# Layer-0 spatial gating buffers and their schedule across the engines, with the ScalarE start-up sequence reordered

A Trainium2 kernel in raw Bass, reviewed for correctness before it was run.

## The reference

~~~python
import math
import jax, jax.numpy as jnp
from jax import lax
import numpy as np
D_MODEL = 2048
BATCH = 1
SEQ = 256
DEPTH = 2
HEAD_DIM = 128
A_WIDTH = D_MODEL // 2
A_GROUPS = A_WIDTH // 128
CHUNK = 128
B_HEADS = (D_MODEL // 2) // HEAD_DIM
B_WIDTH = B_HEADS * HEAD_DIM
DILATED_PAIRS = ((128, 1), (512, 4), (2048, 16))
ATT_BLOCK = 128
C_HEADS = D_MODEL // HEAD_DIM
C_WIDTH = C_HEADS * HEAD_DIM
D_FF = 4 * D_MODEL
N_EVEN = (DEPTH + 1) // 2
N_ODD = DEPTH // 2
RMS_EPS = 1e-6
LN_EPS = 1e-5
kernel_name = "hybrid_gmlp_dilated_stickbreak_trunk"
def rmsnorm(x, g):
    xf = x.astype(jnp.float32)
    y = xf * lax.rsqrt(jnp.mean(xf * xf, axis=-1, keepdims=True) + RMS_EPS)
    return (y * g.astype(jnp.float32)).astype(x.dtype)
def layernorm(x, g, b):
    xf = x.astype(jnp.float32)
    mu = jnp.mean(xf, axis=-1, keepdims=True)
    var = jnp.mean(jnp.square(xf - mu), axis=-1, keepdims=True)
    y = (xf - mu) * lax.rsqrt(var + LN_EPS)
    return (y * g.astype(jnp.float32) + b.astype(jnp.float32)).astype(x.dtype)
def alibi_slopes(n):
    return jnp.exp2(-8.0 * (jnp.arange(n, dtype=jnp.float32) + 1.0) / n)
def spatial_gating_unit(u, v, ln_g, ln_b, w_s, b_s):
    bsz, t, _ = v.shape
    v = layernorm(v, ln_g, ln_b)
    vg = v.reshape(bsz, t // CHUNK, CHUNK, A_GROUPS, A_WIDTH // A_GROUPS)
    w = jnp.tril(w_s).astype(v.dtype)
    mixed = jnp.einsum('gij,bcjgd->bcigd', w, vg) + b_s.T.astype(v.dtype)[None, None, :, :, None]
    return u * mixed.reshape(bsz, t, A_WIDTH)
def dilated_branch(q, k, v, window, dilation, slopes):
    bsz, t, h, dh = q.shape
    blk = ATT_BLOCK
    win_sub = window // dilation
    period = dilation * blk
    tp = -(-t // period) * period
    pad = tp - t
    sub_len = tp // dilation
    nb = sub_len // blk
    def to_sub(a):
        a = jnp.pad(a, ((0, 0), (0, pad), (0, 0), (0, 0)))
        a = a.reshape(bsz, sub_len, dilation, h, dh).transpose(0, 2, 3, 1, 4)
        return a.reshape(bsz, dilation, h, nb, blk, dh)
    qs, ks, vs = to_sub(q), to_sub(k), to_sub(v)
    def with_prev(a):
        prev = jnp.concatenate([jnp.zeros_like(a[:, :, :, :1]), a[:, :, :, :-1]], axis=3)
        return jnp.concatenate([prev, a], axis=4)
    kw, vw = with_prev(ks), with_prev(vs)
    s = jnp.einsum('brhnqe,brhnke->brhnqk', qs, kw).astype(jnp.float32)
    qi = jnp.arange(blk)[:, None]
    kj = jnp.arange(2 * blk)[None, :]
    dist = qi + blk - kj
    band = (dist >= 0) & (dist <= win_sub)
    first = (jnp.arange(nb) == 0)[:, None, None] & (kj < blk)[None]
    valid = band[None] & ~first
    bias = -slopes[:, None, None] * (dist * dilation).astype(jnp.float32)[None]
    s = s + bias[None, None, :, None]
    s = jnp.where(valid[None, None, None], s, -jnp.inf)
    m = jnp.max(s, axis=-1, keepdims=True)
    p = jnp.exp(s - m)
    den = jnp.sum(p, axis=-1, keepdims=True)
    o = jnp.einsum('brhnqk,brhnke->brhnqe', p, vw.astype(jnp.float32)) / den
    lse = (m + jnp.log(den))[..., 0]
    o = o.reshape(bsz, dilation, h, sub_len, dh).transpose(0, 3, 1, 2, 4).reshape(bsz, tp, h, dh)[:, :t]
    lse = lse.reshape(bsz, dilation, h, sub_len).transpose(0, 3, 1, 2).reshape(bsz, tp, h)[:, :t]
    return o, lse
def dilated_mixture(q, k, v):
    slopes = alibi_slopes(q.shape[2])
    outs, lses = [], []
    for window, dilation in DILATED_PAIRS:
        o, lse = dilated_branch(q, k, v, window, dilation, slopes)
        outs.append(o)
        lses.append(lse)
    wts = jax.nn.softmax(jnp.stack(lses, axis=0), axis=0)
    o = jnp.sum(wts[..., None] * jnp.stack(outs, axis=0), axis=0)
    return o.astype(q.dtype)
def gmlp_dilated_layer(h, w_in, ln_g, ln_b, w_s, b_s, w_out):
    bsz, t, _ = h.shape
    z = h @ w_in
    u, va, q, k, vb = jnp.split(z, [A_WIDTH, 2 * A_WIDTH, 2 * A_WIDTH + B_WIDTH, 2 * A_WIDTH + 2 * B_WIDTH], axis=-1)
    a_out = spatial_gating_unit(jax.nn.gelu(u, approximate=False), jax.nn.gelu(va, approximate=False), ln_g, ln_b, w_s, b_s)
    q = q.reshape(bsz, t, B_HEADS, HEAD_DIM) * (HEAD_DIM ** -0.5)
    k = k.reshape(bsz, t, B_HEADS, HEAD_DIM)
    vb = vb.reshape(bsz, t, B_HEADS, HEAD_DIM)
    b_out = dilated_mixture(q, k, vb).reshape(bsz, t, B_WIDTH)
    return jnp.concatenate([a_out, b_out], axis=-1) @ w_out
def stick_breaking_attention(q, k, v):
    bsz, h, t, dh = q.shape
    nb = t // ATT_BLOCK
    qb = q.reshape(bsz, h, nb, ATT_BLOCK, dh).transpose(2, 0, 1, 3, 4)
    kpos = jnp.arange(t)
    def block(args):
        qblk, start = args
        z = jnp.einsum('bhqe,bhke->bhqk', qblk, k).astype(jnp.float32)
        qpos = start + jnp.arange(ATT_BLOCK)
        causal = kpos[None, :] < qpos[:, None]
        log_1m_beta = jnp.where(causal, jax.nn.log_sigmoid(-z), 0.0)
        rev = lax.cumsum(log_1m_beta, axis=3, reverse=True)
        excl = jnp.concatenate([rev[..., 1:], jnp.zeros_like(rev[..., :1])], axis=-1)
        a = jnp.where(causal, jnp.exp(jax.nn.log_sigmoid(z) + excl), 0.0)
        return jnp.einsum('bhqk,bhke->bhqe', a.astype(v.dtype), v)
    o = lax.map(block, (qb, jnp.arange(nb) * ATT_BLOCK))
    return o.transpose(1, 0, 3, 2, 4).reshape(bsz, t, h * dh)
def stick_breaking_layer(h, w_in, w_out):
    bsz, t, _ = h.shape
    q, k, v = jnp.split(h @ w_in, 3, axis=-1)
    def heads(a):
        return a.reshape(bsz, t, C_HEADS, HEAD_DIM).transpose(0, 2, 1, 3)
    o = stick_breaking_attention(heads(q) * (HEAD_DIM ** -0.5), heads(k), heads(v))
    return o @ w_out
def squared_relu_mlp(h, w1, w2):
    return jnp.square(jax.nn.relu(h @ w1)) @ w2
def setup_inputs(seed: int = 0) -> dict:
    key = jax.random.key(seed)
    ks = jax.random.split(key, 16)
    f32 = jnp.float32
    def nrm(k, shape, scale):
        return jax.random.normal(k, shape, f32) * scale
    def gain(k, shape):
        return 1.0 + 0.02 * jax.random.normal(k, shape, f32)
    return {
        "x": jax.random.normal(ks[0], (BATCH, SEQ, D_MODEL), f32),
        "norm_pre_mix": gain(ks[1], (DEPTH, D_MODEL)),
        "norm_post_mix": gain(ks[2], (DEPTH, D_MODEL)),
        "norm_pre_ffn": gain(ks[3], (DEPTH, D_MODEL)),
        "norm_post_ffn": gain(ks[4], (DEPTH, D_MODEL)),
        "ab_w_in": nrm(ks[5], (N_EVEN, D_MODEL, 2 * A_WIDTH + 3 * B_WIDTH), D_MODEL ** -0.5),
        "sgu_ln_g": gain(ks[6], (N_EVEN, A_WIDTH)),
        "sgu_ln_b": nrm(ks[7], (N_EVEN, A_WIDTH), 0.02),
        "sgu_w": nrm(ks[8], (N_EVEN, A_GROUPS, CHUNK, CHUNK), CHUNK ** -0.5),
        "sgu_b": 1.0 + nrm(ks[9], (N_EVEN, A_GROUPS, CHUNK), 0.1),
        "ab_w_out": nrm(ks[10], (N_EVEN, A_WIDTH + B_WIDTH, D_MODEL), (A_WIDTH + B_WIDTH) ** -0.5),
        "sb_w_in": nrm(ks[11], (N_ODD, D_MODEL, 3 * C_WIDTH), D_MODEL ** -0.5),
        "sb_w_out": nrm(ks[12], (N_ODD, C_WIDTH, D_MODEL), C_WIDTH ** -0.5),
        "ffn_w1": nrm(ks[13], (DEPTH, D_MODEL, D_FF), D_MODEL ** -0.5),
        "ffn_w2": nrm(ks[14], (DEPTH, D_FF, D_MODEL), D_FF ** -0.5),
    }
def reference(x, norm_pre_mix, norm_post_mix, norm_pre_ffn, norm_post_ffn,
              ab_w_in, sgu_ln_g, sgu_ln_b, sgu_w, sgu_b, ab_w_out,
              sb_w_in, sb_w_out, ffn_w1, ffn_w2):
    for layer in range(DEPTH):
        h = rmsnorm(x, norm_pre_mix[layer])
        i = layer // 2
        if layer % 2 == 0:
            y = gmlp_dilated_layer(h, ab_w_in[i], sgu_ln_g[i], sgu_ln_b[i], sgu_w[i], sgu_b[i], ab_w_out[i])
        else:
            y = stick_breaking_layer(h, sb_w_in[i], sb_w_out[i])
        x = x + rmsnorm(y, norm_post_mix[layer])
        h = rmsnorm(x, norm_pre_ffn[layer])
        y = squared_relu_mlp(h, ffn_w1[layer], ffn_w2[layer])
        x = x + rmsnorm(y, norm_post_ffn[layer])
    return x
_drawn_inputs = setup_inputs
def setup_inputs(seed=0):
    import zlib
    import numpy as np
    out = dict(_drawn_inputs(seed))
    spreads = {}
    factors = {'norm_post_mix': 2.941,
     'norm_pre_ffn': 3.245,
     'norm_post_ffn': 10.363,
     'sgu_ln_g': 6.931,
     'sgu_ln_b': 7.124}
    for name, (base, spread) in spreads.items():
        noise = np.random.default_rng([zlib.crc32(name.encode()), seed]).standard_normal(out[name].shape)
        drawn = base * np.exp(spread * noise) if base else spread * noise
        out[name] = __import__('jax').numpy.asarray(drawn.astype(out[name].dtype))
    for name, factor in factors.items():
        out[name] = (out[name] * factor).astype(out[name].dtype)
    return out
~~~

## The kernel before

This version passed the check below.

Parts that the change does not touch are left out, as marked.

~~~python
from contextlib import ExitStack
import numpy as np
import concourse.bass as bass
from concourse import mybir
F32 = mybir.dt.float32
F32R = mybir.dt.float32r
ALU = mybir.AluOpType
ACT = mybir.ActivationFunctionType
AX = mybir.AxisListType
P = 128
T = 256
TB = T // P
D = 2048
KT = D // P
NC = 512
TICKS = KT // 2
QUARTERS = 4
RING = 4
A_W = D // 2
GROUPS = A_W // P
LAYERS = 2
DFF = 4 * D
FGROUPS = DFF // D
HG = 4
L0_HEADS = 8
L1_GROUPS = 4
SCALE = float(P) ** -0.5
RMS_EPS = 1e-6
LN_EPS = 1e-5
TRI = 3 * P
FAR = 1e30
ROW_HALVES = [(b, slice(h * D // 2, (h + 1) * D // 2)) for b in range(TB) for h in range(2)]
WARM_UP = 8
X_PARTS = 4
U_IN0, U_OUT0, U_FFN0, U_IN1, U_OUT1, U_FFN1, UNITS = 0, 10, 14, 46, 58, 62, 94
OUT_ORDER = ([(u, s) for u in range(3) for s in range(6)] + [(u, s) for u in range(3) for s in (6, 7)]
             + [(3, s) for s in range(8)])
OUT_BUF = [0, 1, 2, 0]
OUT_POST = {20: 0, 22: 1, 24: 2}
# ... lines 40 to 51 left out
def trunk_kernel(nc, x_in, pre_mix, post_mix, pre_ffn, post_ffn, ab_w_in, ln_g, ln_b, sgu_w, sgu_b,
                 ab_w_out, sb_w_in, sb_w_out, ffn_w1, ffn_w2, shapes, out):
    ctx = ExitStack()
    with ctx:
        def sb(name, shape, dt=F32):
            return ctx.enter_context(nc.sbuf_tensor(name, shape, dt))
        def sem(name):
            return ctx.enter_context(nc.semaphore(name))
        x_sb = sb("x_sb", [P, TB, D])
        y_sb = sb("y_sb", [P, TB, D])
        act_hi = sb("act_hi", [P, KT, T], F32R)
        act_lo = sb("act_lo", [P, KT, T], F32R)
        hid_hi = sb("hid_hi", [P, KT, T], F32R)
        hid_lo = sb("hid_lo", [P, KT, T], F32R)
        w_raw = sb("w_raw", [P, QUARTERS, 4, NC])
        w_hi = sb("w_hi", [P, RING, 2, NC], F32R)
        w_lo = sb("w_lo", [P, RING, 2, NC], F32R)
        gpost = sb("gpost", [P, D])
        cst = sb("cst", [P, 3 * TRI + 3 * P])
        gpre = sb("gpre", [P, 4 * KT])
        qT = sb("qT", [P, HG, T])
        kT = sb("kT", [P, HG, T])
        v_sb = sb("v_sb", [P, TB, NC])
        sgu_wT = sb("sgu_wT", [P, GROUPS, P])
        sgu_bb = sb("sgu_bb", [P, GROUPS, P])
        zs = sb("zs", [P, HG, TRI])
        tmp = sb("tmp", [P, HG, TRI])
        ssy = sb("ssy", [P, TB, 4])
        ssx = sb("ssx", [P, TB, 2])
        rst = sb("rst", [P, 10])
        neg_half = sb("neg_half", [P, 2])
        warm = sb("warm", [P, 2])
        rs_bc = sb("rs_bc", [P, T])
        bn = sb("bn", [P, TB, 2, 6])
        bna = sb("bna", [P, TB, 2])
        mx = sb("mx", [P, 2, HG])
        den = sb("den", [P, 2, HG])
        rden = sb("rden", [P, 2, HG])
        ps = ctx.enter_context(nc.psum_tensor("ps", [P, 8, 512], F32))
        ident, suffix, minus_ones = (cst[:, i * P:(i + 1) * P] for i in range(3))
        far_c, count_c, mask_c = (cst[:, 3 * P + i * TRI:3 * P + (i + 1) * TRI] for i in range(3))
        va_n = y_sb[:, 0, :].rearrange("p (b c) -> p b c", b=TB)
        uT = y_sb[:, 1, :].rearrange("p (f t) -> p f t", t=T)
        sgu_nat = v_sb[:, :, :].rearrange("p b (g j) -> p (b g) j", j=P)
        gain_rows = tmp[0:4 * KT, HG - 1, 0:P]
        relu_t, sq_t = qT, kT
        junk = tmp[:, 0:HG, :].rearrange("p h c -> p (h c)")
        junk_x = zs[:, 0:HG, :].rearrange("p h c -> p (h c)")
        rs_rep = junk[:, 0:T].rearrange("p (b j) -> p b j", b=TB)
        rs_tiles = rs_bc[:, :].unsqueeze(1).broadcast_to([P, HG, T])
        lng_b, lnb_b = gpost[:, 0:A_W], gpost[:, A_W:D]
        def bank2(b):
            return ps[:, 2 * b:2 * b + 2, :]
        def bank2_tiles(b):
            return bank2(b).rearrange("p b (f t) -> p (b f) t", t=T)
        s_x = [sem(f"s_x{i}") for i in range(3)]
        s_id = sem("s_id")
        s_cst = sem("s_cst")
        s_ones = sem("s_ones")
        s_row0 = sem("s_row0")
        s_rows = sem("s_rows")
        s_sguw = sem("s_sguw")
        s_sgub = sem("s_sgub")
        raw_landed = [sem(f"raw_landed{i}") for i in range(QUARTERS)]
        s_w0 = sem("s_w0")
        s_gp = sem("s_gp")
        s_out = sem("s_out")
        hi_ready = sem("hi_ready")
        lo_ready = sem("lo_ready")
        pe_ticks = sem("pe_ticks")
        s_block0 = sem("s_block0")
        post_done = sem("post_done")
        act_post = sem("act_post")
        s_tril = sem("s_tril")
        s_half = sem("s_half")
        s_warm = sem("s_warm")
        s_mean = sem("s_mean")
        s_pow = sem("s_pow")
        s_prepT = sem("s_prepT")
        s_prep = sem("s_prep")
        s_ssx = sem("s_ssx")
        s_ssy = sem("s_ssy")
        s_yg = sem("s_yg")
        s_ysum = sem("s_ysum")
        s_yl = sem("s_yl")
        s_xupd = sem("s_xupd")
        s_dve = sem("s_dve")
        s_rep = sem("s_rep")
        s_rt = sem("s_rt")
        s_tr = sem("s_tr")
        s_ehi = sem("s_ehi")
        s_elo = sem("s_elo")
        s_y0 = sem("s_y0")
        f_relu, f_sq, f_hi = sem("f_relu"), sem("f_sq"), sem("f_hi")
        s_ln = sem("s_ln")
        s_mix, s_gate, s_ghi, s_glo = sem("s_mix"), sem("s_gate"), sem("s_ghi"), sem("s_glo")
        s_sgt = sem("s_sgt")
        s_sc = sem("s_sc")
        s_zs = sem("s_zs")
        s_sm = sem("s_sm")
        s_ex = sem("s_ex")
# ... lines 153 to 165 left out
        def _(sp):
            def load_quarter(u, q, w, k0, col):
                if not (isinstance(u, int) and u == 0):
                    sp.wait_ge(lo_ready, 8 * u + (2 * q - 6))
                src = w[bass.ds(k0 + 4 * P * q, 4 * P), bass.ds(col, NC)].rearrange("(k p) n -> p k n", p=P)
# ... lines 171 to 242 left out
        def _(pool):
            nc.gpsimd.memset(rs_bc[:, :], 0.0).then_inc(s_warm, 1)
            nc.gpsimd.memset(neg_half[:, :], -0.5).then_inc(s_half, 1)
            pool.wait_ge(s_half, 1)
            done = 0
            def power(cols):
                nonlocal done
                done += 1
                pool.wait_ge(s_mean, done)
                nc.gpsimd.tensor_tensor(rst[:, cols], rst[:, cols], neg_half[:, 0:cols.stop - cols.start], ALU.pow
                                        ).then_inc(s_pow, 1)
            rs_y0, rs_y1, rs_x, rs_ln = slice(2, 3), slice(3, 4), slice(6, 8), slice(8, 10)
            power(rs_x)
            pool.wait_ge(s_sguw, 16)
            nc.gpsimd.affine_select(out=sgu_nat, in_=sgu_nat, compare_op=ALU.is_ge, fill=0.0, base=0,
                                    pattern=[[0, GROUPS], [-1, P]], channel_multiplier=1).then_inc(s_tril, 1)
            power(rs_ln)
            for layer in range(LAYERS):
                for cols in (rs_y0, rs_y1, rs_x):
                    power(cols)
                pool.wait_ge(s_xupd, 2 * X_PARTS * (2 * layer + 1))
                nc.gpsimd.memset(y_sb[:, :, :], 0.0).then_inc(s_y0, 1)
                for cols in (rs_y0, rs_y1, rs_x) if layer == 0 else (rs_y0, rs_y1):
                    power(cols)
        @block.scalar
        def _(act):
            def conv(u, t):
                if isinstance(u, int) and 8 * u + t == 0:
                    act.wait_ge(s_w0, 16)
                else:
                    act.wait_ge(raw_landed[t // 2], 16 * (u + 1))
                if not (isinstance(u, int) and 8 * u + t < RING):
                    act.wait_ge(pe_ticks, 8 * u + (t - RING + 1))
                h = 2 * (t % 2)
                nc.scalar.activation(w_hi[:, t % RING, :, :], w_raw[:, t // 2, h:h + 2, :], ACT.Copy
                                     ).then_inc(hi_ready, 1)
            def conv_at(u, t):
                if t < 4:
                    conv(u, t + 4)
                elif not (isinstance(u, int) and u == UNITS - 1):
                    conv(u + 1, t - 4)
            def unit(u, post, extras=None, first=1):
                for t in range(first, TICKS):
                    for f in (extras or {}).get(t, []):
                        f()
                    conv_at(u, t)
                post()
                if not (isinstance(u, int) and u == UNITS - 1):
                    conv(u + 1, 4)
            def unit_finished(u):
                act.wait_ge(pe_ticks, 8 * u + 8)
            def nothing():
                pass
            def evacuate(k, j):
                act.wait_ge(s_tr, 8 * k + j + 1)
                b = 2 + j if j < 6 else j - 4
                for i in range(2):
                    kt = 2 * j + i
                    last = nc.scalar.activation(act_hi[:, kt, :], ps[:, b, i * T:(i + 1) * T], ACT.Copy,
                                                scale=gpre[:, k * KT + kt:k * KT + kt + 1])
                last.then_inc(s_ehi, 1)
            def fill(k, u):
                for j in range(8):
                    if k == 0 or 2 <= j < 5:
                        conv(u, j)
                    evacuate(k, j)
                    if k == 0 and j >= 4:
                        squares_x_half(k, j - 4)
                    elif k and j in (3, 4):
                        squares_x_half(k, j - 1)
            squares = [0, 0]
            def junk_free():
                for semaphore, n in zip((s_ssx, s_ssy), squares):
                    if n:
                        act.wait_ge(semaphore, n)
            def squares_x_half(k, i):
                b, half = ROW_HALVES[i]
                if k:
                    act.wait_ge(s_xupd, 2 * X_PARTS * (k - 1) + 2 * (i + 1))
                else:
                    for semaphore in ((s_x[2],) if i % 2 else s_x[0:2]):
                        act.wait_ge(semaphore, 16)
                junk_free()
                squares[0] += 1
                nc.scalar.activation(junk_x[:, 0:D // 2], x_sb[:, b, half], ACT.Square,
                                     accum_out=ssx[:, b, i % 2:i % 2 + 1]).then_inc(s_ssx, 1)
            def square_y(src, c, b):
                junk_free()
                squares[1] += 1
                nc.scalar.activation(junk[:, 2 * NC:3 * NC], src, ACT.Square, accum_out=ssy[:, b, c:c + 1]
                                     ).then_inc(s_ssy, 1)
            def transition(k, u, source, ready):
                for b in range(TB):
                    ready(b)
                    square_y(source[b], 3, b)
                    if k < 4:
                        if b == 0:
                            conv(u, 0)
                            conv(u, 1)
                        else:
                            squares_x_half(k, 0)
                            squares_x_half(k, 1)
                            fill(k, u)
            def l0_exp(grp):
                act.wait_ge(s_sm, 4 * grp + 4)
                nc.scalar.activation(zs[:, :, :], zs[:, :, :], ACT.Exp).then_inc(s_ex, 1)
            def l0_copy_pT(n):
                act.wait_ge(s_pT, n + 1)
                b = 2 * (n % 2)
                nc.scalar.activation(tmp[:, b:b + 2, :], ps[:, 6:8, 0:TRI], ACT.Copy).then_inc(s_pc, 1)
            def o_hi(n, b, tile):
                act.wait_ge(s_o, n + 1)
                nc.scalar.activation(hid_hi[:, bass.ds(tile, 2), :],
                                     ps[:, 6 + b, :].rearrange("p (h t) -> p h t", t=T), ACT.Copy).then_inc(s_ohi, 1)
            def l0_extras(grp):
                return {9: [lambda: l0_exp(grp)], 13: [lambda: l0_copy_pT(2 * grp)],
# ... lines 359 to 376 left out
            def l1_extras(grp):
                return {4: [lambda: l1_logs(0, grp)], 6: [lambda: l1_logs(1, grp)],
                        9: [lambda: l1_weights(0, grp)], 11: [lambda: o_hi(2 * grp + 4, 0, 4 * grp)],
                        14: [lambda: l1_weights(1, grp)], 15: [lambda: o_hi(2 * grp + 5, 1, 4 * grp + 2)]}
            def qkv_group(u, extras):
                for i in range(3):
                    unit(u + i, nothing, {t - 8 * i: f for t, f in extras.items() if 8 * i < t < 8 * i + 8})
# ... lines 384 to 393 left out
                        act.wait_ge(pe_ticks, 8 * u0 + t)
                        sum_squares_psum(u0, OUT_POST[t])
                    conv_at(u0 + t // 8, t % 8)
                def ready(b):
                    if b == 0:
                        act.wait_ge(s_block0, k)
                    else:
                        act.wait_ge(pe_ticks, 8 * u0 + 32)
                transition(k, u0 + 4, [ps[:, b, :] for b in range(TB)], ready)
            def ffn(u0, layer):
                f0 = 16 * layer
                def up(g, jj, par):
                    u, f = u0 + 8 * g + 2 * jj + par, f0 + 4 * g + 2 * jj + par
                    def post():
                        act.wait_ge(f_relu, f + 1)
                        act.wait_ge(post_done, u)
                        nc.scalar.activation(sq_t[:, :, :], relu_t[:, :, :], ACT.Square).then_inc(f_sq, 1)
                        act.wait_ge(f_sq, f + 1)
                        nc.scalar.activation(hid_hi[:, bass.ds(8 * jj + 4 * par, 4), :], sq_t[:, :, :], ACT.Copy
                                             ).then_inc(f_hi, 1)
                    unit(u, post)
                def group_up(g):
                    with act.Fori(0, 2) as jj:
                        for par in range(2):
                            up(g, jj, par)
                with act.Fori(0, FGROUPS - 1) as g:
                    group_up(g)
                    with act.Fori(0, 2) as jj:
                        for par in range(2):
                            unit(u0 + 8 * g + 4 + 2 * jj + par, nothing)
                group_up(FGROUPS - 1)
                total = [junk[:, b * NC:(b + 1) * NC] for b in range(TB)]
                u = u0 + 8 * (FGROUPS - 1) + 4
                def ready(b, j=3):
                    act.wait_ge(s_ysum, 8 * layer + 2 * j + b + 1)
                for j in range(3):
                    def post(j=j):
                        for b in range(TB):
                            ready(b, j)
                            square_y(total[b], j, b)
                    unit(u + j, post)
                for t in range(1, 4):
                    conv_at(u + 3, t)
                transition(2 * layer + 2, u + 4, total, ready)
            def load_gain_rows(i, g, l, signal):
                act.dma_start(tmp[i * KT:(i + 1) * KT, HG - 1, 0:P], g[l].rearrange("(k p) -> k p", p=P)
                              ).then_inc(signal, 16)
            load_gain_rows(0, pre_mix, 0, s_row0)
            act.dma_start(ident, shapes[:, 0:P]).then_inc(s_id, 16)
            act.dma_start(cst[:, P:3 * P], shapes[:, P:3 * P]).then_inc(s_ones, 16)
            for i, (g, l) in enumerate(((pre_ffn, 0), (pre_mix, 1), (pre_ffn, 1))):
                load_gain_rows(i + 1, g, l, s_rows)
            act.wait_ge(s_half, 1)
            nc.scalar.activation(warm[:, :], neg_half[:, :], ACT.Copy)
            act.wait_ge(s_prepT, 1)
            nc.scalar.activation(gpre[:, 0:KT], ps[:, 0, 0:KT], ACT.Copy).then_inc(s_prep, 1)
            act.wait_ge(s_prep, 1)
            fill(0, 0)
            def gelu_v(j):
                unit_finished(j)
                act.wait_ge(s_pow, 1)
                for b in range(TB):
                    last = nc.scalar.activation(va_n[:, b, j * NC:(j + 1) * NC], ps[:, 2 * j + b, :], ACT.Gelu,
                                                scale=rst[:, 6 + b:7 + b])
                last.then_inc(act_post, 1)
            def gelu_u(j):
                act.wait_ge(post_done, 3 + j)
                nc.scalar.activation(uT[:, 4 * j:4 * j + 4, :], (qT, kT)[j][:, :, :], ACT.Gelu).then_inc(act_post, 1)
            def gate_hi(m):
                act.wait_ge(s_gate, m + 1)
                nc.scalar.activation(hid_hi[:, 2 * m:2 * m + 2, :],
                                     gated, ACT.Copy
                                     ).then_inc(s_ghi, 1)
            gated = junk[:, 512:1024].rearrange("p (g t) -> p g t", t=T)
            def small_parts():
                act.wait_ge(s_prepT, 2)
                nc.scalar.activation(gpre[:, KT:4 * KT], ps[:, 5, KT:4 * KT], ACT.Copy).then_inc(s_prep, 1)
                act.wait_ge(s_prepT, 4)
                nc.scalar.activation(sgu_wT[:, :, :], ps[:, 6:8, :].rearrange("p b (g i) -> p (b g) i", i=P), ACT.Copy
                                     ).then_inc(s_prep, 1)
            unit(0, lambda: gelu_v(0), first=4)
            unit(1, lambda: gelu_v(1), {6: [small_parts]})
            for j in range(2):
                unit(2 + j, lambda j=j: gelu_u(j))
            qkv_group(4, {m + 1: [lambda m=m: gate_hi(m)] for m in range(4)})
            qkv_group(7, l0_extras(0))
            out_phase(U_OUT0, l0_extras(1), 1)
            ffn(U_FFN0, 0)
            qkv_group(U_IN1, {})
            with act.Fori(1, L1_GROUPS) as g:
                qkv_group(U_IN1 + 3 * g, l1_extras(g - 1))
            out_phase(U_OUT1, l1_extras(L1_GROUPS - 1), 3)
            ffn(U_FFN1, 1)
        @block.vector
        def _(dve):
            steps, powers = [0], [0]
            def chain(ins):
                steps[0] += 1
                ins.then_inc(s_dve, 1)
                dve.wait_ge(s_dve, steps[0])
            def conv(u, t):
                dve.wait_ge(hi_ready, 8 * u + (t + 1))
                h = 2 * (t % 2)
                nc.vector.tensor_tensor(w_lo[:, t % RING, :, :], w_raw[:, t // 2, h:h + 2, :],
                                        w_hi[:, t % RING, :, :].bitcast(F32), ALU.subtract).then_inc(lo_ready, 1)
            def conv_at(u, t):
                if t < 4:
                    conv(u, t + 4)
                elif not (isinstance(u, int) and u == UNITS - 1):
                    conv(u + 1, t - 4)
            def unit(u, post, extras=None, first=1):
                for t in range(first, TICKS):
                    for f in (extras or {}).get(t, []):
                        f()
                    conv_at(u, t)
                post()
                if not (isinstance(u, int) and u == UNITS - 1):
                    conv(u + 1, 4)
            def unit_finished(u):
                dve.wait_ge(pe_ticks, 8 * u + 8)
            def rsqrt(dst, src, scale, eps):
                nc.vector.tensor_scalar(dst, src, scale, eps, ALU.mult, ALU.add).then_inc(s_mean, 1)
                powers[0] += 1
                dve.wait_ge(s_pow, powers[0])
            def raise_power(ins):
                ins.then_inc(s_mean, 1)
                powers[0] += 1
                return powers[0]
            def update_x(k, b, power, parts):
                dve.wait_ge(s_pow, power)
                dve.wait_ge(s_yl, 2 * k - 1 + b)
                for i in parts:
                    cols = slice(i * D // X_PARTS, (i + 1) * D // X_PARTS)
                    nc.vector.scalar_tensor_tensor(x_sb[:, b, cols], y_sb[:, b, cols], rst[:, 2 + b:3 + b],
                                                   x_sb[:, b, cols], ALU.mult, ALU.add).then_inc(s_xupd, 1)
# ... lines 529 to 537 left out
            def fill(k, u):
                for j in range(8):
                    if k == 0 or 1 <= j < 5:
                        conv(u, j)
                    if k == 0 or j >= 1:
                        evacuate(k, j)
                    if k and j == 5:
                        power = mean_x(k)
                    if k and j == 6:
                        scale_rows(power)
                if k:
# ... lines 549 to 562 left out
            def transition(k, u, take):
# ... lines 564 to 574 left out
                if k < 4:
                    conv(u, 0)
                take(1, 0)
                power = mean_y(1)
# ... lines 579 to 614 left out
            def o_lo(n, b, tile):
                dve.wait_ge(s_ohi, n + 1)
                nc.vector.tensor_tensor(hid_lo[:, bass.ds(tile, 2), :], ps[:, 6 + b, :].rearrange("p (h t) -> p h t", t=T),
                                        hid_hi[:, bass.ds(tile, 2), :].bitcast(F32), ALU.subtract).then_inc(s_olo, 1)
            def l0_extras(grp):
# ... lines 620 to 635 left out
            def l1_extras(grp):
# ... lines 637 to 641 left out
                return e
            def qkv_group(u, extras):
                def post_q():
                    unit_finished(u)
# ... lines 646 to 684 left out
            def ffn(u0, layer):
                f0 = 16 * layer
                def up(g, jj, par):
                    u, f = u0 + 8 * g + 2 * jj + par, f0 + 4 * g + 2 * jj + par
                    def post():
# ... lines 690 to 693 left out
                        tiles = bass.ds(8 * jj + 4 * par, 4)
                        nc.vector.tensor_tensor(hid_lo[:, tiles, :], sq_t[:, :, :], hid_hi[:, tiles, :].bitcast(F32),
                                                ALU.subtract).then_inc(post_done, 1)
                    unit(u, post)
# ... lines 698 to 715 left out
                k = 2 * layer + 2
                total = [junk[:, b * NC:(b + 1) * NC] for b in range(TB)]
                def complete(j, b):
                    if j:
# ... lines 720 to 725 left out
                    cols = slice(j * NC, (j + 1) * NC)
                    return nc.vector.tensor_tensor(y_sb[:, b, cols], total[b], gpost[:, cols], ALU.mult)
                for j in range(3):
                    def post(j=j):
                        unit_finished(u3 + j)
                        dve.wait_ge(post_done, u3 + j)
                        for b in range(TB):
                            complete(j, b)
                        gained(j, 0)
                        gained(j, 1).then_inc(post_done, 1)
                    unit(u3 + j, post)
                for t in range(1, 4):
                    conv_at(u3 + 3, t)
                def take(b, step):
                    if step == 0:
                        if b == 0:
                            dve.wait_ge(s_block0, k)
                            dve.wait_ge(post_done, u3 + 3)
                        else:
                            unit_finished(u3 + 3)
                        complete(3, b)
                    else:
                        gained(3, b).then_inc(s_yl, 1)
                        dve.wait_ge(s_yl, 2 * k - 1 + b)
                transition(k, u3 + 4, take)
            dve.wait_ge(s_ones, 16)
            fill(0, 0)
            def stats_v(j):
                dve.wait_ge(act_post, j + 1)
                for b in range(TB):
                    last = nc.vector.bn_stats(bn[:, b, j, :], va_n[:, b, j * NC:(j + 1) * NC])
                last.then_inc(post_done, 1)
            def layernorm_v(step):
                if step == 0:
                    dve.wait_ge(post_done, 2)
                    for b in range(TB):
                        chain(nc.vector.bn_aggr(bna[:, b, :], bn[:, b, :, :]))
                    rsqrt(rst[:, 8:10], bna[:, :, 1], 1.0, LN_EPS)
                    for b in range(TB):
                        nc.vector.tensor_scalar(va_n[:, b, :], va_n[:, b, :], bna[:, b, 0:1], rst[:, 8 + b:9 + b],
                                                ALU.subtract, ALU.mult).then_inc(s_ln, 1)
                else:
                    dve.wait_ge(s_ln, step + 1)
                    dve.wait_ge(s_sgub, 48)
                    g = (lng_b if step == 1 else lnb_b).unsqueeze(1).broadcast_to([P, TB, A_W])
                    nc.vector.tensor_tensor(va_n, va_n, g, ALU.mult if step == 1 else ALU.add).then_inc(s_ln, 1)
            def post_u(j):
                unit_finished(2 + j)
                nc.vector.tensor_tensor((qT, kT)[j][:, :, :], bank2_tiles(j), rs_tiles, ALU.mult).then_inc(post_done, 1)
            mixed = junk[:, 0:512].rearrange("p (g c i) -> p g c i", g=2, i=P)
            gated = junk[:, 512:1024].rearrange("p (g t) -> p g t", t=T)
            def gate(m):
                dve.wait_ge(s_mix, m + 1)
                dve.wait_ge(act_post, 4)
                bias = sgu_bb[:, 2 * m:2 * m + 2, :].unsqueeze(2).broadcast_to([P, 2, TB, P])
                nc.vector.tensor_tensor(mixed, ps[:, 6 + m % 2, :].rearrange("p (g c i) -> p g c i", g=2, i=P), bias,
                                        ALU.add).then_inc(s_sgt, 1)
                dve.wait_ge(s_sgt, m + 1)
                nc.vector.tensor_tensor(gated, junk[:, 0:512].rearrange("p (g t) -> p g t", t=T),
                                        uT[:, 2 * m:2 * m + 2, :], ALU.mult).then_inc(s_gate, 1)
            def gate_lo(m):
                dve.wait_ge(s_ghi, m + 1)
                nc.vector.tensor_tensor(hid_lo[:, 2 * m:2 * m + 2, :], gated,
                                        hid_hi[:, 2 * m:2 * m + 2, :].bitcast(F32), ALU.subtract).then_inc(s_glo, 1)
            power_x = mean_x(0)
            unit(0, lambda: stats_v(0), first=4)
            unit(1, lambda: stats_v(1), {1: [lambda: scale_rows(power_x)], 3: [lambda: scale_tiles(0)]})
            unit(2, lambda: post_u(0), {1 + i: [lambda i=i: layernorm_v(i)] for i in range(3)})
            unit(3, lambda: post_u(1))
            gates = {1: [lambda: gate(0)], 5: [lambda: gate_lo(3)]}
            for m in range(1, 4):
                gates[1 + m] = [lambda m=m: gate_lo(m - 1), lambda m=m: gate(m)]
            qkv_group(4, gates)
            qkv_group(7, l0_extras(0))
            out_phase(U_OUT0, l0_extras(1), 1)
            ffn(U_FFN0, 0)
            qkv_group(U_IN1, {})
            with dve.Fori(1, L1_GROUPS) as g:
                qkv_group(U_IN1 + 3 * g, l1_extras(g - 1))
            out_phase(U_OUT1, l1_extras(L1_GROUPS - 1), 3)
            ffn(U_FFN1, 1)
        @block.tensor
        def _(pe):
            def mm(dst, lhsT, rhs, start, stop):
                return nc.tensor.matmul(dst, lhsT, rhs, start=start, stop=stop, skip_group_check=True)
            def tick_tokens(buf, s, slot, hi, lo, ready):
                pe.wait_ge(lo_ready, ready)
                for i in range(2):
                    kt = 2 * s + i
                    for b in range(TB):
                        dst, tok = ps[:, 2 * buf + b, :], slice(b * P, (b + 1) * P)
                        mm(dst, hi[:, kt, tok], w_hi[:, slot, i, :], kt == 0, False)
                        mm(dst, hi[:, kt, tok], w_lo[:, slot, i, :], False, False)
                        last = mm(dst, lo[:, kt, tok], w_hi[:, slot, i, :], False, kt == KT - 1)
                last.then_inc(pe_ticks, 1)
            def tick_features(buf, s, slot, hi, lo, ready):
                pe.wait_ge(lo_ready, ready)
                for i in range(2):
                    kt = 2 * s + i
                    for f in range(4):
                        dst, cols = ps[:, 2 * buf + f // 2, (f % 2) * T:(f % 2 + 1) * T], slice(f * P, (f + 1) * P)
                        mm(dst, w_hi[:, slot, i, cols], hi[:, kt, :], kt == 0 and f % 2 == 0, False)
                        mm(dst, w_hi[:, slot, i, cols], lo[:, kt, :], False, False)
                        last = mm(dst, w_lo[:, slot, i, cols], hi[:, kt, :], False, kt == KT - 1)
                last.then_inc(pe_ticks, 1)
            def closing_ticks(buf, u):
                for b in range(TB):
                    for s in range(4, TICKS):
                        if b == 0:
                            pe.wait_ge(lo_ready, 8 * u + s + 1)
                        for i in range(2):
                            kt = 2 * s + i
                            dst, tok, slot = ps[:, 2 * buf + b, :], slice(b * P, (b + 1) * P), s % RING
                            mm(dst, hid_hi[:, kt, tok], w_hi[:, slot, i, :], False, False)
                            mm(dst, hid_hi[:, kt, tok], w_lo[:, slot, i, :], False, False)
                            last = mm(dst, hid_lo[:, kt, tok], w_hi[:, slot, i, :], False, kt == KT - 1)
                        if b == 1:
                            last.then_inc(pe_ticks, 1)
                    if b == 0:
                        last.then_inc(s_block0, 1)
            def unit(u, tick, buf, hi=act_hi, lo=act_lo, fresh=None, extras=None, before=None, closing=False):
                need = u if fresh is not None else u - 1
                if not (isinstance(need, int) and need <= 0):
                    pe.wait_ge(post_done, need)
                for s in range(TICKS):
                    for f in (extras or {}).get(s, []):
                        f()
                    if fresh is not None:
                        late_transposes(fresh, s)
                        pe.wait_ge(s_elo, 8 * fresh + s + 1)
                    if closing and s == 4:
                        closing_ticks(buf, u)
                        break
# ... lines 859 to 883 left out
            def late_transposes(k, s):
# ... lines 885 to 892 left out
                for j in pairs:
                    if j >= 6:
                        pe.wait_ge(s_elo, 8 * k + j - 5)
                    if k == 0 or j >= 6:
                        transpose_pair(j, 0)
                    transpose_pair(j, 1).then_inc(s_tr, 1)
                if k and s == 4:
                    transpose_scales(k)
            def transpose_scales(k):
# ... lines 902 to 960 left out
            def l1_extras(grp):
# ... lines 962 to 964 left out
                return e
            def qkv_group(u, extras, fresh=None):
                for i, tick in enumerate((tick_features, tick_features, tick_tokens)):
                    unit(u + i, tick, i, fresh=fresh if i == 0 else None,
                         extras={t - 8 * i: f for t, f in extras.items() if 8 * i <= t < 8 * i + 8})
            def out_phase(u0, extras, ready):
                for t, (u, s) in enumerate(OUT_ORDER):
                    for f in extras.get(t, []):
                        f()
                    if s == 0:
                        pe.wait_ge(post_done, u0 + (1 if u == 3 else 0 if u == 2 else -1))
                    if t < 6 or t in (18, 19):
                        for semaphore, value in ready(s):
                            pe.wait_ge(semaphore, value)
                    if t == 28:
                        closing_ticks(OUT_BUF[u], u0 + 3)
                        break
                    tick_tokens(OUT_BUF[u], s, t % RING, hid_hi, hid_lo, 8 * u0 + t + 1)
            def ffn(u0, k):
                def up(g):
# ... lines 985 to 991 left out
                def down_unit(g, jj, par, closing=False):
                    def hidden_ready(s):
                        if s % 2 == 0:
                            pe.wait_ge(post_done, u0 + 8 * g + (s // 2 + 1))
                    unit(u0 + 8 * g + 4 + 2 * jj + par, tick_tokens, par, hid_hi, hid_lo,
                         before=hidden_ready, closing=closing)
                unit(u0, tick_features, 0, fresh=k)
# ... lines 999 to 1037 left out
            unit(3, tick_features, 1)
            qkv_group(4, {1 + m: [lambda m=m: mix(m)] for m in range(4)})
            qkv_group(7, l0_extras(0))
            def ready0(s):
                if s < 4:
# ... lines 1043 to 1047 left out
            transposes(2, U_IN1)
            qkv_group(U_IN1, {}, fresh=2)
            with pe.Fori(1, L1_GROUPS) as g:
                qkv_group(U_IN1 + 3 * g, l1_extras(g - 1))
            out_phase(U_OUT1, l1_extras(L1_GROUPS - 1), lambda s: [(s_olo, 4 + s + 1)])
            transposes(3, U_FFN1)
            ffn(U_FFN1, 3)
_INS = ['x', 'norm_pre_mix', 'norm_post_mix', 'norm_pre_ffn', 'norm_post_ffn', 'ab_w_in', 'sgu_ln_g', 'sgu_ln_b',
        'sgu_w', 'sgu_b', 'ab_w_out', 'sb_w_in', 'sb_w_out', 'ffn_w1', 'ffn_w2']
_OUT = ((1, T, D), 'float32')
def kernel(**inputs):
# ... lines 1059 to 1067 left out
    for name, a in arrays.items():
        args.append(nc.dram_tensor(name, a.shape, _mybir.dt.from_np(a.dtype), kind="ExternalInput").ap())
    args.append(nc.dram_tensor("out_dram", _OUT[0], _mybir.dt.from_np(_np.dtype(_OUT[1])), kind="ExternalOutput").ap())
# ... lines 1071 to 1074 left out
~~~

## The change

The change shortens the serial path of the layer-0 gating stage. The gated product gets two alternating buffers in `junk`, so VectorE can produce group `m` before it computes the low part of group `m-1`, and ScalarE takes each high part one tick later. At start-up the warm-up activation becomes `Gelu`, so its table is loaded early. The first weight conversion moves ahead of the wait for the gain transposes.

~~~diff
--- before.py
+++ after.py
@@ -98,8 +98,9 @@
         junk = tmp[:, 0:HG, :].rearrange("p h c -> p (h c)")
         junk_x = zs[:, 0:HG, :].rearrange("p h c -> p (h c)")
         rs_rep = junk[:, 0:T].rearrange("p (b j) -> p b j", b=TB)
         rs_tiles = rs_bc[:, :].unsqueeze(1).broadcast_to([P, HG, T])
+        gated = [junk[:, i * 512:(i + 1) * 512].rearrange("p (g t) -> p g t", t=T) for i in (1, 2)]
         lng_b, lnb_b = gpost[:, 0:A_W], gpost[:, A_W:D]
         def bank2(b):
             return ps[:, 2 * b:2 * b + 2, :]
         def bank2_tiles(b):
@@ -302,9 +303,9 @@
                                                 scale=gpre[:, k * KT + kt:k * KT + kt + 1])
                 last.then_inc(s_ehi, 1)
             def fill(k, u):
                 for j in range(8):
-                    if k == 0 or 2 <= j < 5:
+                    if 2 <= j < 5 or k == 0 and j > 0:
                         conv(u, j)
                     evacuate(k, j)
                     if k == 0 and j >= 4:
                         squares_x_half(k, j - 4)
@@ -440,12 +441,13 @@
                               ).then_inc(signal, 16)
             load_gain_rows(0, pre_mix, 0, s_row0)
             act.dma_start(ident, shapes[:, 0:P]).then_inc(s_id, 16)
             act.dma_start(cst[:, P:3 * P], shapes[:, P:3 * P]).then_inc(s_ones, 16)
+            act.wait_ge(s_half, 1)
+            nc.scalar.activation(warm[:, :], neg_half[:, :], ACT.Gelu)
             for i, (g, l) in enumerate(((pre_ffn, 0), (pre_mix, 1), (pre_ffn, 1))):
                 load_gain_rows(i + 1, g, l, s_rows)
-            act.wait_ge(s_half, 1)
-            nc.scalar.activation(warm[:, :], neg_half[:, :], ACT.Copy)
+            conv(0, 0)
             act.wait_ge(s_prepT, 1)
             nc.scalar.activation(gpre[:, 0:KT], ps[:, 0, 0:KT], ACT.Copy).then_inc(s_prep, 1)
             act.wait_ge(s_prep, 1)
             fill(0, 0)
@@ -461,11 +463,9 @@
                 nc.scalar.activation(uT[:, 4 * j:4 * j + 4, :], (qT, kT)[j][:, :, :], ACT.Gelu).then_inc(act_post, 1)
             def gate_hi(m):
                 act.wait_ge(s_gate, m + 1)
                 nc.scalar.activation(hid_hi[:, 2 * m:2 * m + 2, :],
-                                     gated, ACT.Copy
-                                     ).then_inc(s_ghi, 1)
-            gated = junk[:, 512:1024].rearrange("p (g t) -> p g t", t=T)
+                                     gated[m % 2], ACT.Copy).then_inc(s_ghi, 1)
             def small_parts():
                 act.wait_ge(s_prepT, 2)
                 nc.scalar.activation(gpre[:, KT:4 * KT], ps[:, 5, KT:4 * KT], ACT.Copy).then_inc(s_prep, 1)
                 act.wait_ge(s_prepT, 4)
@@ -474,9 +474,9 @@
             unit(0, lambda: gelu_v(0), first=4)
             unit(1, lambda: gelu_v(1), {6: [small_parts]})
             for j in range(2):
                 unit(2 + j, lambda j=j: gelu_u(j))
-            qkv_group(4, {m + 1: [lambda m=m: gate_hi(m)] for m in range(4)})
+            qkv_group(4, {m + 2: [lambda m=m: gate_hi(m)] for m in range(4)})
             qkv_group(7, l0_extras(0))
             out_phase(U_OUT0, l0_extras(1), 1)
             ffn(U_FFN0, 0)
             qkv_group(U_IN1, {})
@@ -772,30 +772,31 @@
             def post_u(j):
                 unit_finished(2 + j)
                 nc.vector.tensor_tensor((qT, kT)[j][:, :, :], bank2_tiles(j), rs_tiles, ALU.mult).then_inc(post_done, 1)
             mixed = junk[:, 0:512].rearrange("p (g c i) -> p g c i", g=2, i=P)
-            gated = junk[:, 512:1024].rearrange("p (g t) -> p g t", t=T)
             def gate(m):
                 dve.wait_ge(s_mix, m + 1)
                 dve.wait_ge(act_post, 4)
+                if m:
+                    dve.wait_ge(s_gate, m)
                 bias = sgu_bb[:, 2 * m:2 * m + 2, :].unsqueeze(2).broadcast_to([P, 2, TB, P])
                 nc.vector.tensor_tensor(mixed, ps[:, 6 + m % 2, :].rearrange("p (g c i) -> p g c i", g=2, i=P), bias,
                                         ALU.add).then_inc(s_sgt, 1)
                 dve.wait_ge(s_sgt, m + 1)
-                nc.vector.tensor_tensor(gated, junk[:, 0:512].rearrange("p (g t) -> p g t", t=T),
+                nc.vector.tensor_tensor(gated[m % 2], junk[:, 0:512].rearrange("p (g t) -> p g t", t=T),
                                         uT[:, 2 * m:2 * m + 2, :], ALU.mult).then_inc(s_gate, 1)
             def gate_lo(m):
                 dve.wait_ge(s_ghi, m + 1)
-                nc.vector.tensor_tensor(hid_lo[:, 2 * m:2 * m + 2, :], gated,
+                nc.vector.tensor_tensor(hid_lo[:, 2 * m:2 * m + 2, :], gated[m % 2],
                                         hid_hi[:, 2 * m:2 * m + 2, :].bitcast(F32), ALU.subtract).then_inc(s_glo, 1)
             power_x = mean_x(0)
             unit(0, lambda: stats_v(0), first=4)
             unit(1, lambda: stats_v(1), {1: [lambda: scale_rows(power_x)], 3: [lambda: scale_tiles(0)]})
             unit(2, lambda: post_u(0), {1 + i: [lambda i=i: layernorm_v(i)] for i in range(3)})
             unit(3, lambda: post_u(1))
             gates = {1: [lambda: gate(0)], 5: [lambda: gate_lo(3)]}
             for m in range(1, 4):
-                gates[1 + m] = [lambda m=m: gate_lo(m - 1), lambda m=m: gate(m)]
+                gates[1 + m] = [lambda m=m: gate(m), lambda m=m: gate_lo(m - 1)]
             qkv_group(4, gates)
             qkv_group(7, l0_extras(0))
             out_phase(U_OUT0, l0_extras(1), 1)
             ffn(U_FFN0, 0)
~~~

## The check

The check is the build for the chip, then a run in the instruction-level simulator with its race detector on. The run must end, and the outputs must be finite and agree with the reference within bounds. The ways it can end:

A. it passes
B. a data race: two accesses to the same memory (SBUF, PSUM or DRAM) that nothing orders, a PSUM bank conflict among them
C. a semaphore race: a wait that different increments can meet, or an increment or clear that is not ordered with a wait and can change what the wait sees
D. deadlock or hang: instructions wait on each other for ever, whether the build finds the cycle, the simulator stops, or the run times out
E. NaN or inf turns up in an output or on the way
F. wrong values: finite, but they differ from the reference by more than the check allows
G. a read of memory that was never written or still holds another tile's data, or an access out of bounds
H. the build refuses the kernel: no space, an operand or instruction that the hardware rules do not allow, or a check of the builder such as low-precision accumulation
I. the chip stops the program with an error

## The review, before the run

**`mixed`, `junk[:, 0:512]`.** This is still a single buffer. Previously `gate(m)` came after `gate_lo(m-1)`, whose wait on `s_ghi` implied that the product reading `mixed` had finished. That implication is gone, because `gate(m)` now runs first. `if m: dve.wait_ge(s_gate, m)` replaces it: count `m` means the products of gates 0..m-1 have completed. Only the product increments `s_gate`, once per gate. The read after write inside a gate keeps `dve.wait_ge(s_sgt, m + 1)`.

**`gated[m % 2]`.** VectorE order is g0 | g1, lo0 | g2, lo1 | g3, lo2 | lo3.
- `gate(2)` overwrites buffer 0. Its readers are `gate_hi(0)` and `gate_lo(0)`. `gate_lo(0)` waited for `s_ghi >= 1` one tick earlier, so the ScalarE read is over. `gate_lo(0)` is an earlier instruction on the same queue, with the `s_sgt` wait between, as in the old code.
- `gate(3)` on buffer 1 follows `gate_lo(1)` and `s_ghi >= 2` in the same way.
- `gate_hi(m)` waits for `s_gate >= m+1` and `gate_lo(m)` for `s_ghi >= m+1`. All three sites use the same parity.

**New footprint, columns 1024:1536 of `junk`.** `tmp` has 4 × 384 = 1536 columns, so the slice ends exactly at the edge. It covers `gain_rows`, which is columns 1152:1280 on partitions 0..63. Those rows are read by PE transposes, and ScalarE waits for them in `small_parts` during unit 1. `gate(1)` runs in unit 4 after `s_mix >= 2`, later in PE order, and after `act_post >= 4`, later in ScalarE order.

The next writers of the region are `l0_copy_pT` and `square_y`. Both are reached only after group-0 softmax steps that VectorE issues after `gate_lo(3)`. `rs_rep` lies in columns 0:256, and `junk_x` is `zs`.

**Deadlock over unit 4.** ScalarE now calls `gate_hi(m)` at tick m+2.
- VectorE tick 2 needs `s_ghi >= 1`. ScalarE reaches it after `conv(4,5)`, which needs `pe_ticks >= 34`, meaning PE ticks 0 and 1. `mix(0)` precedes PE tick 1.
- VectorE tick 3 needs `s_ghi >= 2`. ScalarE first does `conv(4,6)`, needing 35, and then waits for `gate(1)`, already issued at tick 2.
- VectorE tick 4 needs `s_ghi >= 3`, behind `conv(4,7)`, needing 36.
- VectorE tick 5 needs `s_ghi >= 4`, behind `conv(5,0)`, needing 37, which is PE tick 4 after `mix(3)`.

Weights for PE ticks 0..4 are converted before tick 1, so PE reaches all four mixes. A cycle would need `mix(m)` to wait for the low part of group `m-1`. With two banks, `6 + m % 2`, a wait on group `m-2` suffices. That body is not shown, so it deserves the least trust.

**Banks 6 and 7.** The reads of these banks are unchanged and remain in increasing `m`. On VectorE only `gate_lo`, which does not touch PSUM, changes place.

**Start-up.** `conv(0, 0)` runs once before the fill. The new condition `2 <= j < 5 or k == 0 and j > 0` skips only j=0 at k=0 and is unchanged for k>0. `hi_ready` still counts in order 1..8.

It waits only for `s_w0`. No DMA shown on ScalarE or Pool signals it, so it should come from the sync queue, whose first-unit loads have no `lo_ready` wait. PE does not write `w_hi`, and PE use of it is gated by `lo_ready`.

The `Gelu` warm-up reads `neg_half` after `s_half`, and its output is unused. The three gain-row DMAs that signal `s_rows` move behind that wait but keep their semaphore and counts.

**Scope, shapes and numerics.** `gated` is now an enclosing-scope list, and both local definitions are removed. Each entry is [P, 2, 256], matching `hid_hi[:, 2*m:2*m+2, :]`. `s_glo` still rises in order 0..3. The arithmetic is identical.

Chances: A 0.89, B 0.04, C 0.01, D 0.03, E 0.005, F 0.01, G 0.005, H 0.005, I 0.005.

Forecast: A.

## The result

The version passed the check.

## An earlier try

An earlier version of this change failed with a data race:

~~~text
RaceCondition: Single-core race (core 0)
WRITE(tmp) without proper synchronization with prior op READ(tmp) which is DVE instruction #73, but this WRITE is only synchronized with DVE instructions through #72.
Prior Instruction I-3061 : DVE TensorTensor wait:S[s_sgt]>=1 out=[dt.float32@tmp_set+512:[[1536, 128], [1, 512]]] in=[dt.float32@tmp_set:[[1536, 128], [1, 512]], dt.float32@y_sb_set+2048:[[4096, 128], [1, 512]]] op=AluOpType.mult  update:S[s_gate]++1
Current Instruction I-3066 : DVE TensorTensor wait:S[act_post]>=4 out=[dt.float32@tmp_set:[[1536, 128], [1, 512]]] in=[dt.float32@ps_set+3584:[[4096, 128], [1, 512]], dt.float32@sgu_bb_set+256:[[1024, 128], [128, 2], [0, 2], [1, 128]]] op=AluOpType.add  update:S[s_sgt]++1
~~~

From that version to this one:

~~~diff
--- before.py
+++ after.py
@@ -770,18 +770,20 @@
                     g = (lng_b if step == 1 else lnb_b).unsqueeze(1).broadcast_to([P, TB, A_W])
                     nc.vector.tensor_tensor(va_n, va_n, g, ALU.mult if step == 1 else ALU.add).then_inc(s_ln, 1)
             def post_u(j):
                 unit_finished(2 + j)
                 nc.vector.tensor_tensor((qT, kT)[j][:, :, :], bank2_tiles(j), rs_tiles, ALU.mult).then_inc(post_done, 1)
             mixed = junk[:, 0:512].rearrange("p (g c i) -> p g c i", g=2, i=P)
             def gate(m):
                 dve.wait_ge(s_mix, m + 1)
                 dve.wait_ge(act_post, 4)
+                if m:
+                    dve.wait_ge(s_gate, m)
                 bias = sgu_bb[:, 2 * m:2 * m + 2, :].unsqueeze(2).broadcast_to([P, 2, TB, P])
                 nc.vector.tensor_tensor(mixed, ps[:, 6 + m % 2, :].rearrange("p (g c i) -> p g c i", g=2, i=P), bias,
                                         ALU.add).then_inc(s_sgt, 1)
                 dve.wait_ge(s_sgt, m + 1)
                 nc.vector.tensor_tensor(gated[m % 2], junk[:, 0:512].rearrange("p (g t) -> p g t", t=T),
                                         uT[:, 2 * m:2 * m + 2, :], ALU.mult).then_inc(s_gate, 1)
             def gate_lo(m):
                 dve.wait_ge(s_ghi, m + 1)
                 nc.vector.tensor_tensor(hid_lo[:, 2 * m:2 * m + 2, :], gated[m % 2],
~~~

## Which parts matter

Each of these was run through the same check:

- the change without its part at lines 306 to 447 (from `if k == 0 or 2 <= j < 5:`) of the kernel before: passed the check
- the change without its part at lines 465 to 478 (from `gated, ACT.Copy`) of the kernel before: passed the check

## Why

The riskiest place is `mixed`, the single scratch at `junk[:, 0:512]`. In the kernel before, `gate_lo(m - 1)` stood before `gate(m)`. Its wait on `s_ghi` covered the old product, because ScalarE raises `s_ghi` only after its own wait on `s_gate`. The change puts `gate(m)` first, so that cover is lost.

The line that replaces it is `dve.wait_ge(s_gate, m)` under `if m:`. Each product raises `s_gate` by one, so value `m` means the products of gates 0 to m-1 are done with `mixed`.

The earlier try decides this point. It lacked only that wait and failed with a race on `tmp`. The prior instruction waits for `S[s_sgt]>=1`, reads columns 0:512 and updates `s_gate`, which makes it the product of `gate(0)`. The current instruction reads `ps_set+3584`, which is bank 7, and `sgu_bb_set+256`, which makes it the add of `gate(1)`. Both are VectorE instructions, so program order on one engine was not accepted as order.

The same hole would be open at `gate(2)`. By then VectorE's waits on `s_ghi` have reached only 1, which covers the product of group 0 and not of group 1; no other wait in the code shown covers the latter. A wait on a count one lower would wait for nothing at `gate(1)`, as in the earlier try (not run).

The two `gated` buffers are closed as follows. `gate(2)` overwrites buffer 0. ScalarE's read of it is covered because `gate_lo(0)` waited for `s_ghi >= 1` one tick earlier. VectorE's own read in `gate_lo(0)` is covered by `dve.wait_ge(s_sgt, m + 1)`, since the add it waits for was issued after that read. `gate(3)` and buffer 1 follow the same pattern.

The second buffer ends at column 1535, the last of `tmp`, and overlaps `gain_rows` at columns 1152:1280. `gate(1)` waits for `act_post` to reach 4. ScalarE gives the fourth increment in unit 3, after `small_parts` in unit 1 has waited for `s_prepT`.

The schedule does not lock. In VectorE order `gate(m + 1)` stands before `gate_lo(m)`. In ScalarE order `gate_hi(m)` stands after `conv(4, m + 5)`, or after `conv(5, 0)` for m = 3. That conversion needs `pe_ticks >= 34 + m`, so PE must finish ticks 0 to m+1 of unit 4. The weights for those ticks were converted before VectorE's tick 1. PE's `mix` body is left out; the passing run covers it.

At start-up, `conv(0, 0)` is called once early, and `k == 0 and j > 0` removes its copy in `fill`. Leaving the old condition would run it twice and put `hi_ready` one ahead for good (not run). The run with the start-up part left out also passed, so the rest does not need that part.

The run without the ScalarE gate part is the surprising one. There `gate_hi` always reads columns 512:1024, so for odd `m` it copies the previous group's product. It passed. A plausible account is that `hid_lo` is computed as the true product minus whatever is in `hid_hi`, so the two still sum to nearly the right value. What grows is the product of `hid_lo` and `w_lo`, which the matmuls leave out, and the rounding of the larger `hid_lo` to its F32R tile. The access order also holds there: VectorE waits for `hi_ready` of `conv(4, 6)`, which ScalarE issues after `gate_hi(1)`, before `gate(2)` rewrites buffer 0.

The evidence does not settle how large that error is. It does show that this check does not enforce the parity on ScalarE.

## On a chip

The pass gives no time, so whether the early `Gelu` and the reordered gates save anything is open. The Trainium skill's page "ScalarE: Activation LUTs" says a switch of table set costs about 2.66 µs and that functions are evaluated from fitted tables. Nothing shown is a run on a chip.

## The review in hindsight

The forecast was right. The deciding step was to ask what the old position of `gate_lo(m-1)` had guaranteed for `mixed`, to write "That implication is gone", and to find the `s_gate` wait that replaces it. The earlier try failed at exactly that spot.

The least trust went to the `mix` body, which is left out. That was a fair place for doubt, since it could not be read, and the passing run shows no fault there. The failing run concerns the reuse of `mixed`, which the review had already worked out.

The line "All three sites use the same parity" is true of the code. It was not what the pass depended on: the run in which ScalarE ignores the parity passed as well. The expression in `gate_lo`, a subtraction of the actual `hid_hi`, shows why a wrong high part can be absorbed.

## What to carry to other kernels

When two steps on one engine are swapped to overlap work, list every buffer whose reuse was ordered only by a wait inside the step that moved. Doubling one buffer does not protect the single scratch beside it; check that some wait covers the last reader of that scratch, even within one engine. In a split into high and low parts where the low part is the value minus the stored high part, a stale high part can still pass a bounds check, so read the buffer indices by hand.
